# A change to a kernel

A Trainium2 kernel in raw Bass. Each change is traced through the code before it is run; then its result is given, and at the end why.

## The inputs

From the reference program:

~~~python
D_MODEL = 2048
BATCH = 1
SEQ = 512
DEPTH = 2
CTX_LEN = 256
GRID_W = 64
D_MIX = D_MODEL
POOL_WIDTH = D_MIX // 4
POOL_WINDOWS = (2, 4, 8, 16)
POOL_GROUPS = 4
FNET_WIDTH = D_MIX // 4
FNET_HEADS = 4
MLA_HEADS = 8
QK_NOPE_DIM = 128
QK_ROPE_DIM = 64
QK_HEAD_DIM = QK_NOPE_DIM + QK_ROPE_DIM
V_HEAD_DIM = 128
MLA_WIDTH = MLA_HEADS * V_HEAD_DIM
Q_LORA_RANK = D_MODEL // 4
KV_LORA_RANK = D_MODEL // 4
N_FREQ_PER_AXIS = QK_ROPE_DIM // 4
ROPE_THETA = 10000.0
EPS = 1e-6
Q_BLOCK = 128
SM_SCALE = QK_HEAD_DIM ** -0.5
OFF_POOL = 0
OFF_POOL_GATE = OFF_POOL + POOL_WIDTH
OFF_FNET = OFF_POOL_GATE + POOL_WIDTH
OFF_FNET_GATE = OFF_FNET + FNET_WIDTH
OFF_CQ = OFF_FNET_GATE + FNET_WIDTH
OFF_CKV = OFF_CQ + Q_LORA_RANK
OFF_KROPE = OFF_CKV + KV_LORA_RANK
OFF_MLA_GATE = OFF_KROPE + QK_ROPE_DIM
D_IN = OFF_MLA_GATE + MLA_WIDTH
kernel_name = 'hybrid_pool_fnet_mla_diffusion_block'
_drawn_inputs = setup_inputs
def setup_inputs(seed: int = 0) -> dict:
    key = jax.random.key(seed)
    ks = jax.random.split(key, 20)
    f32 = jnp.float32
    nrm = lambda k, shape, s: jax.random.normal(k, shape, f32) * s
    gpc = POOL_WIDTH // POOL_GROUPS
    gfc = FNET_WIDTH // FNET_HEADS
    return {
        'x': nrm(ks[0], (BATCH, SEQ, D_MODEL), 1.0),
        'c': nrm(ks[1], (BATCH, D_MODEL), 1.0),
        'ctx': nrm(ks[2], (BATCH, CTX_LEN, D_MODEL), 1.0),
        'c_ctx': nrm(ks[3], (D_MODEL,), 1.0),
        'norm_w': 1.0 + nrm(ks[4], (DEPTH, D_MODEL), 0.02),
        'w_ada': nrm(ks[5], (DEPTH, D_MODEL, 3 * D_MODEL), 0.5 * D_MODEL ** -0.5),
        'b_ada': nrm(ks[6], (DEPTH, 3 * D_MODEL), 0.02),
        'w_in': nrm(ks[7], (DEPTH, D_MODEL, D_IN), D_MODEL ** -0.5),
        'pool_w': nrm(ks[8], (DEPTH, POOL_GROUPS, gpc, gpc), gpc ** -0.5),
        'pool_scale': 1.0 + nrm(ks[9], (DEPTH, POOL_WIDTH), 0.1),
        'fnet_w': nrm(ks[10], (DEPTH, FNET_HEADS, gfc, gfc), gfc ** -0.5),
        'q_norm_w': 1.0 + nrm(ks[11], (DEPTH, Q_LORA_RANK), 0.02),
        'w_uq': nrm(ks[12], (DEPTH, Q_LORA_RANK, MLA_HEADS * QK_HEAD_DIM), Q_LORA_RANK ** -0.5),
        'kv_norm_w': 1.0 + nrm(ks[13], (DEPTH, KV_LORA_RANK), 0.02),
        'w_ukv': nrm(ks[14], (DEPTH, KV_LORA_RANK, MLA_HEADS * (QK_NOPE_DIM + V_HEAD_DIM)), KV_LORA_RANK ** -0.5),
        'q_head_norm_w': 1.0 + nrm(ks[15], (DEPTH, QK_HEAD_DIM), 0.02),
        'k_head_norm_w': 1.0 + nrm(ks[16], (DEPTH, QK_HEAD_DIM), 0.02),
        'w_out': nrm(ks[17], (DEPTH, D_MIX, D_MODEL), D_MIX ** -0.5),
    }
def setup_inputs(seed=0):
    import zlib
    import numpy as np
    out = dict(_drawn_inputs(seed))
    spreads = {}
    factors = {'ctx': 8.0,
     'c_ctx': 3.013,
     'norm_w': 8.0,
     'b_ada': 4.193,
     'pool_scale': 4.31,
     'q_norm_w': 8.0,
     'w_uq': 4.451,
     'kv_norm_w': 8.0,
     'q_head_norm_w': 8.0,
     'k_head_norm_w': 8.0}
    for name, (base, spread) in spreads.items():
        noise = np.random.default_rng([zlib.crc32(name.encode()), seed]).standard_normal(out[name].shape)
        drawn = base * np.exp(spread * noise) if base else spread * noise
        out[name] = __import__('jax').numpy.asarray(drawn.astype(out[name].dtype))
    for name, factor in factors.items():
        out[name] = (out[name] * factor).astype(out[name].dtype)
    return out
~~~

## The kernel

This version passes the check below. Parts that the changes do not touch are left out, as marked.

~~~python
from contextlib import ExitStack
import numpy as np
import concourse.bass as bass
from concourse import mybir
F32 = mybir.dt.float32
F32R = mybir.dt.float32r
ALU = mybir.AluOpType
ACT = mybir.ActivationFunctionType
AX_X = mybir.AxisListType.X
P = 128
D_MODEL = 2048
SEQ = 512
CTX = 256
TOK = SEQ + CTX
DEPTH = 2
KT = D_MODEL // P
GRID_W = 64
GROUPS = 4
# ... lines 19 to 28 left out
LT = SEQ // P
SLOT_N = 256
COL_POOL, COL_POOL_GATE, COL_FNET, COL_FNET_GATE = 0, 512, 1024, 1536
COL_CQ, COL_CKV, COL_KROPE, COL_MLA_GATE = 2048, 2560, 3072, 3136
PR_ADA, PR_NORM, PR_POOL, PR_QN, PR_KVN = 0, 48, 64, 68, 72
PR_QH, PR_QHR, PR_KH, PR_KHR, PR_N = 76, 77, 78, 79, 80
T_GATE, T_POOL, T_FNET, T_CQ, T_CKV, T_KROPE, T_MLA = 0, 8, 12, 16, 20, 24, 25
MM_IN = 33
class Link:
    def __init__(self, engine, sem, base=0):
        self.engine, self.sem, self.base, self.n = engine, sem, base, 0
# ... lines 40 to 43 left out
def build(nc, x, c, ctx, c_ctx, norm_w, w_ada, b_ada, w_in, pool_w, pool_scale, fnet_w, q_norm_w,
# ... lines 45 to 50 left out
    with ExitStack() as stack:
        def sb(name, n):
            return stack.enter_context(nc.sbuf_tensor(name, [P, n], F32))
        def sem(name):
            return stack.enter_context(nc.semaphore(name))
        def per_layer(name):
            return [sem(f"{name}{l}") for l in range(DEPTH)]
        def pair(name):
            return [[sem(f"{name}{l}_{b}") for b in range(2)] for l in range(DEPTH)]
        base = (nc.sbuf_base + 63) // 64 * 64
        HALF = KT * TOK
        R_N, W_N, WH_N, C_N, F_N = 2 * HALF, 2 * KT * SLOT_N, 2 * KT * P, (2 * RT + 1) * TOK, 7424
        W_AT, WH_AT, C_AT, F_AT = R_N, R_N + W_N, R_N + W_N + WH_N, R_N + W_N + WH_N + C_N
        sb("regions", R_N + W_N + WH_N + C_N + F_N + 16)
        def place(name, at, n, dt=F32):
            return nc.alloc_sbuf_tensor_at(name, [P, n], dt, offset=base + 4 * at)
        R_, W_ = place("r_region", 0, R_N), place("w_region", W_AT, W_N)
        C_, F_ = place("c_region", C_AT, C_N), place("f_region", F_AT, F_N)
        def view(region, at, n, k=None):
            v = region[:, at:at + n]
            return v if k is None else v.rearrange("p (k n) -> p k n", k=k)
# ... lines 72 to 75 left out
        w_slot = [view(W_, b * KT * SLOT_N, KT * SLOT_N, KT) for b in range(2)]
        w_lo_ = place("w_lo", W_AT, W_N, F32R)
        w_lo = [view(w_lo_, b * KT * SLOT_N, KT * SLOT_N, KT) for b in range(2)]
        w_hi_ = place("w_hi", WH_AT, WH_N, F32R)
        w_hi = [view(w_hi_, b * KT * P, KT * P, KT) for b in range(2)]
# ... lines 81 to 90 left out
        pad_u = view(C_, 3072, PW)
        win = [view(C_, 3072 + PW, PW), view(C_, 3072 + 2 * PW, PW)]
# ... lines 93 to 100 stand in the diff
        sq_t = [view(F_, 3840 + b * TOK, TOK) for b in range(2)]
        n_diag = view(F_, 5376, TOK)
        o_nat = [view(F_, 6144 + b * 512, 512, LT) for b in range(2)]
        pos_lat = view(F_, 0, 2 * LT * SEQ).rearrange("p (s k n) -> p s k n", s=2, k=LT)
        pos_ctx = view(F_, 4096, 2 * 2 * CTX).rearrange("p (s k n) -> p s k n", s=2, k=2)
        chan = view(F_, 5120, 256)
        chan_w = view(F_, 5376, GROUPS * 256, GROUPS)
        fw = view(F_, 6400, GROUPS * P)
        pw = view(F_, 6912, GROUPS * P, GROUPS)
        f_u = [view(C_, 3072 + b * TOK, TOK) for b in range(2)]
        f_ab = view(C_, 4608, TT * 256, TT)
        kr_w = view(F_, 0, KT * P, KT)
        kr_lo = view(place("kr_lo", F_AT, KT * P, F32R), 0, KT * P, KT)
# ... lines 114 to 139 left out
        sel = sb("sel", 2)
        rope = sb("rope", TOK)
        c_in = sb("c_in", 2 * KT)
        par = [sb(f"par{l}", PR_N) for l in range(DEPTH)]
# ... lines 144 to 152 left out
        ada_v = [a[:, :].rearrange("p (t j) -> p t j", t=2) for a in ada]
        gain_v = [g[:, :].rearrange("p (t j) -> p t j", t=2) for g in gain]
        ps = [stack.enter_context(nc.psum_tensor(f"ps{i}", [P, 1024], F32)) for i in range(4)]
        A, B, C, D = ps
# ... lines 157 to 162 left out
        s_adw = [sem(f"s_adw{b}") for b in range(4)]
        s_ada_mm, s_ada_row, s_ada_col, s_ada_b = sem("s_ada_mm"), sem("s_ada_row"), sem("s_ada_col"), sem("s_ada_b")
        s_gain = sem("s_gain")
        s_spill = sem("s_spill")
        s_link = sem("s_link")
        s_sqt, s_sqa = per_layer("s_sqt"), per_layer("s_sqa")
# ... lines 169 to 174 stand in the diff
        s_fab = per_layer("s_fab")
        s_kw, s_kws, s_ukr, s_krsq = map(sem, ("s_kw", "s_kws", "s_ukr", "s_krsq"))
# ... lines 177 to 187 left out
        s_whi, s_wlo = sem("s_whi"), sem("s_wlo")
# ... lines 189 to 202 left out
        SPLITS = MM_IN + KT
        N_CONST = 6
        N_PAR = 2 * (5 + 2 * 6)
        def q_tok(l):
            return TOK if l < DEPTH - 1 else SEQ
# ... lines 208 to 211 left out
        def at_of(n):
            return n - 1 if n > T_KROPE else n
        def w_cols(w, j):
# ... lines 215 to 220 stand in the diff
        def _(sp):
            for dst, src in ((ident[:, :], k_ident), (dup[:, :], k_dup), (sel[:, :], k_sel), (rope[:, :], k_rope),
                             (c_in[:, 0:KT], c.rearrange("a (p k) -> (a p) k", k=KT)),
                             (c_in[:, KT:2 * KT], c_ctx.rearrange("(p k) -> p k", k=KT))):
                sp.dma_start(dst, src).then_inc(s_const, 16)
            for t in range(TT):
                if t >= 2:
                    sp.wait_ge(s_xt, 4 * (t - 1))
                src = x[0, t * P:(t + 1) * P, :] if t < LT else ctx[0, (t - LT) * P:(t - LT + 1) * P, :]
                sp.dma_start(x_nat[t % 2], src).then_inc(s_xn[t % 2], 16)
            def ada_load(l, i, s):
                src = w_ada[l].rearrange("(p k) n -> p k n", k=KT)
                sp.dma_start(ada_slot[s], src[:, (s % 2) * 8:(s % 2) * 8 + 8, bass.ds((2 * i + s // 2) * 512, 512)])\
# ... lines 234 to 248 stand in the diff
                    if m >= 2:
# ... lines 250 to 267 stand in the diff
                    load_in(12 + j, COL_MLA_GATE + j * SLOT_N, done, j % 2)
                sp.wait_ge(s_mm[l], 31)
                for k in range(RT):
                    src_v = w_ukv[l, k * P:(k + 1) * P, :].rearrange("p (h n) -> p h n", h=HEADS)[:, :, NOPE:]
                    sp.dma_start(v_w[:, k, :].rearrange("p (h n) -> p h n", h=HEADS), src_v).then_inc(s_w[l][0], 16)
                def head_load(hd, b):
                    sp.dma_start(wq[b][:, :, 0:HEAD],
                                 w_uq[l].rearrange("(k p) n -> p k n", p=P)[:, :, bass.ds(hd * HEAD, HEAD)]).then_inc(s_wh[b], 16)
                    sp.dma_start(wk[b],
                                 w_ukv[l].rearrange("(k p) n -> p k n", p=P)[:, :, bass.ds(hd * (NOPE + VDIM), NOPE)])\
                      .then_inc(s_wh[b], 16)
                sp.wait_ge(s_mm[l], MM_IN)
                for b in range(2):
                    head_load(b, b)
                with sp.Fori(1, HEADS // 2) as i:
                    for b in range(2):
                        sp.wait_ge(s_pkn, HEADS * l + 2 * i + b - 1)
                        head_load(2 * i + b, b)
                src_o = w_out[l].rearrange("(k p) n -> p k n", p=P)
                sp.wait_ge(s_pkn, HEADS * (l + 1))
                sp.dma_start(w_slot[0], src_o[:, :, 0:SLOT_N]).then_inc(s_w[l][0], 16)
                sp.wait_ge(s_pv, HEADS * (l + 1))
                sp.dma_start(w_slot[1], src_o[:, :, SLOT_N:2 * SLOT_N]).then_inc(s_w[l][1], 16)
                with sp.Fori(1, 4) as i:
                    for b in range(2):
                        sp.wait_ge(s_cmm[l], 4 * i + 2 * b - 2)
                        sp.dma_start(w_slot[b], src_o[:, :, bass.ds((2 * i + b) * SLOT_N, SLOT_N)]).then_inc(s_w[l][b], 16)
        @block.gpsimd
        def _(pool):
# ... lines 297 to 314 left out
            pool.dma_start(xt_dram[0].rearrange("(k p) t -> p k t", p=P), h).then_inc(s_spill, 16)
            for l in range(DEPTH):
# ... lines 317 to 329 stand in the diff
                for b in range(2):
                    pool.wait_ge(s_gst[b], 80 * l + 16)
                def group_in(g):
                    if g < GROUPS:
                        pool.dma_start(inv[g % 2], k_inv[:, g * TOK:(g + 1) * TOK]).then_inc(s_inv[g % 2], 16)
                    pool.dma_start(gate_in[g % 2][:, 0:nt], gate_dram[l][g * P:(g + 1) * P, 0:nt]).then_inc(s_gin[g % 2], 16)
# ... lines 336 to 341 stand in the diff
                        pool.wait_ge(s_fg, GROUPS * l + g - GROUPS + 1)
                    pool.dma_start(mix_dram[l][g * P:(g + 1) * P, 0:nt], gate_in[g % 2][:, 0:nt]).then_inc(s_mst[g % 2], 16)
# ... lines 344 to 387 left out
                def tile_out(i, b, load_next):
                    n = 4 * i + b
                    if l == 0:
                        pool.wait_ge(s_xnew[0], n + 1)
                        pool.dma_start(xt_dram[1][bass.ds(n * P, P), :], xt[b]).then_inc(s_xst[b], 16)
# ... lines 393 to 397 left out
                    if load_next:
                        pool.dma_start(xt[b][:, 0:nt], xt_dram[l][bass.ds(n * P + 4 * P, P), 0:nt]).then_inc(s_xin[b], 16)
# ... lines 400 to 417 left out
        def _(act):
            def copy(o, i):
                return nc.scalar.activation(o, i, ACT.Copy)
# ... lines 421 to 424 left out
            for t in range(2):
                nc.scalar.activation(cond[:, :, t], c_in[:, t * KT:(t + 1) * KT], ACT.Silu).then_inc(s_cond, 1)
# ... lines 427 to 433 left out
            def stream_square(k, b):
                square(sq_t[b], h[:, bass.ds(k, 1), :].rearrange("p a t -> p (a t)")).then_inc(s_sqt[0], 1)
            stream_square(0, 0)
            stream_square(1, 1)
            with act.Fori(1, KT // 2) as i:
# ... lines 439 to 441 left out
            def ada_copy(i, b):
                act.wait_ge(s_ada_mm, 4 * i + 2 * b + 2)
# ... lines 444 to 450 stand in the diff
            for l in range(DEPTH):
                nq = q_tok(l)
                qt_n = q_tiles(l)
                act.wait_ge(s_ncol, l + 1)
                nc.scalar.activation(root[:, 0:TT], A[:, 0:TT], ACT.Sqrt, bias=eps[:, 0:1], scale=1.0 / D_MODEL).then_inc(s_nroot, 1)
                act.wait_ge(s_gain, 2 * (l + 1))
                def split(n):
                    at = at_of(n)
                    if n == T_KROPE:
                        act.wait_ge(s_kws, 2 * (l + 1))
                        copy(w_hi[0], kr_w).then_inc(s_whi, 1)
                        return
                    if at % 2 == 0:
                        act.wait_ge(s_w[l][at % 4 // 2], 16 * (at // 4) + 16)
                    copy(w_hi[n % 2], w_cols(w_slot, at % 4)).then_inc(s_whi, 1)
# ... lines 466 to 468 left out
                for k in range(KT):
                    act.wait_ge(s_hx, 2 * (KT * l + k + 1))
# ... lines 471 to 476 stand in the diff
                        if at % 2 == 0:
                            act.wait_ge(s_w[l][at // 2], 16 * i + 16 + 16 * ((j + 1) // 4))
                        copy(w_hi[at % 2], w_cols(w_slot, at)).then_inc(s_whi, 1)
# ... lines 480 to 493 stand in the diff
                        act.wait_ge(s_pmm, (l + 1) * GROUPS)
                    else:
                        act.wait_ge(s_fpos, GROUPS * l + g)
                    copy(f_ab[:, 0:4, :], C[:, :].rearrange("p (t n) -> p t n", t=4)).then_inc(s_fab[l], 1)
                    if l == 0:
                        copy(f_ab[:, 4:6, :], D[:, 0:512].rearrange("p (t n) -> p t n", t=2)).then_inc(s_fab[l], 1)
                for j in range(GROUPS):
# ... lines 501 to 504 left out
                    if j == 0:
                        act.wait_ge(s_pl[l], GROUPS * len(seqs_of(l)))
# ... lines 507 to 512 stand in the diff
                    n = nq if j < RT else TOK
                    if j < 2 * RT - 1:
# ... lines 515 to 521 left out
                    copy(ckk[:, j, 0:n], ps[j % 2][:, 0:n]).then_inc(s_ev[l], 1)
# ... lines 523 to 527 left out
                act.wait_ge(s_mm[l], T_KROPE + 1)
# ... lines 529 to 561 left out
                copy(kr, A[:, 0:TOK]).then_inc(s_kr, 1)
                def latent_high(j):
                    n = nq if j < RT else TOK
                    act.wait_ge(s_cn, 2 * RT * l + j + 1)
                    copy((cq_hi, ckv_hi)[j // RT][:, j % RT, 0:n], ckk[:, j, 0:n]).then_inc(s_chi, 1)
                def query_weights_high(p, b):
                    act.wait_ge(s_sw, 2 * HEADS * l + 2 * p + 2)
                    copy(wq_hi, wq[b]).then_inc(s_wqh, 1)
                def key_weights_high(b):
                    copy(wk_hi, wk[b]).then_inc(s_wqh, 1)
                for j in range(RT):
                    latent_high(j)
                for t in range(TT):
                    act.wait_ge(s_vmm, TT * l + t + 1)
                    copy(v_all[:, t, :], (B, A)[t % 2][:, :]).then_inc(s_v, 1)
                    if t == 1:
                        query_weights_high(0, 0)
                def queries(p, b):
                    act.wait_ge(s_pqn, HEADS * l + p + 1)
                    square(sq_q[:, 0:nq], C[:, 0:nq]).then_inc(s_eqn, 1)
# ... lines 582 to 604 left out
                def attend(hd, b, proj, more=True):
                    p, pb = hd + 1, 1 - b
                    def exp(q):
                        lo = 0 if q < LT else SEQ
# ... lines 609 to 674 left out
                for hd in range(HEADS):
                    act.wait_ge(s_om, HEADS * l + hd + 1)
                    copy(act_hi[:, 8 + hd, 0:nq], h[:, 8 + hd, 0:nq]).then_inc(s_ghi, 1)
                act.wait_ge(s_vh, HEADS * (l + 1))
                for k in range(2 * GROUPS):
                    if k in (0, 6):
                        act.wait_ge(s_mi[k // 6], 16 * (l + 1))
                    copy(act_hi[:, k, 0:nq], h[:, k, 0:nq]).then_inc(s_mhi, 1)
                def out_tile(i, j, first=False, last=False):
# ... lines 684 to 692 left out
                    else:
# ... lines 694 to 696 left out
                        copy(o_nat[j % 2], (C, D)[j % 2][:, 0:512].rearrange("p (t n) -> p t n", t=LT)).then_inc(s_oev, 1)
# ... lines 698 to 705 left out
        def _(dve):
            link = Link(dve, s_link)
            tt, ts, stt = nc.vector.tensor_tensor, nc.vector.tensor_scalar, nc.vector.scalar_tensor_tensor
            nc.vector.memset(cond, 0.0).then_inc(s_zero, 1)
# ... lines 710 to 712 left out
            with dve.Fori(0, TT // 2) as i:
                for g in range(0, 8, 2):
                    dve.wait_ge(s_xt, 8 * i + g + 1)
                    nc.vector.tensor_copy(h[:, 4 * (g % 4):4 * (g % 4) + 4, bass.ds((2 * i + g // 4) * P, P)],
                                          bank(g % 4).rearrange("p (k t) -> p k t", k=4)).then_inc(s_xt_dve, 1)
            dve.wait_ge(s_part, 2)
            for l in range(DEPTH):
                nc.vector.tensor_copy(par[l][:, :], ps[2 + l][:, 0:PR_N]).then_inc(s_parc, 1)
            dve.wait_ge(s_parc, 2)
            for b in range(2):
# ... lines 723 to 725 left out
                tt(sq, sq, sq_t[b], ALU.add).then_inc(s_sqa[0], 1)
            with dve.Fori(1, KT // 2) as i:
                for b in range(2):
# ... lines 729 to 746 stand in the diff
                dve.wait_ge(s_nroot, l + 1)
                link(nc.vector.reciprocal(inv_root[:, 0:TT], root[:, 0:TT]))
# ... lines 749 to 753 left out
                def w_low(n):
                    at = at_of(n)
                    dve.wait_ge(s_whi, SPLITS * l + n + 1)
                    if n == T_KROPE:
                        tt(kr_lo, kr_w, w_hi[0].bitcast(F32), ALU.subtract).then_inc(s_wlo, 1)
                    else:
                        tt(w_cols(w_lo, at % 4), w_cols(w_slot, at % 4), w_hi[n % 2].bitcast(F32), ALU.subtract).then_inc(s_wlo, 1)
                def stream_low(k):
                    dve.wait_ge(s_hhi, 2 * (KT * l + k + 1))
                    for t, (a, n) in enumerate(streams):
                        stt(act_lo[:, k, a:a + n], h[:, k, a:a + n], ada[l][:, t * 48 + k:t * 48 + k + 1], hi_f32[:, k, a:a + n],
                            ALU.add, ALU.subtract).then_inc(s_h, 1)
                w_low(0)
                dve.wait_ge(s_nrb, l + 1)
                for k in range(KT):
                    if l > 0 and k % 4 == 0:
                        dve.wait_ge(s_xr[k // 4], 16)
                    for t, (a, n) in enumerate(streams):
                        stt(h[:, k, a:a + n], h[:, k, a:a + n], gain[l][:, t * KT + k:t * KT + k + 1], D[:, a:a + n],
                            ALU.mult, ALU.mult).then_inc(s_hx, 1)
                    if k >= 2:
# ... lines 775 to 785 stand in the diff
                seqs = seqs_of(l)
                width = PW if l == 0 else LAT0 + SEQ + PAD
                def pool_gate(g):
                    dve.wait_ge(s_pmm, GROUPS * l + g + 1)
                    dve.wait_ge(s_gin[g % 2], 64 * l + 16 * (g // 2) + 16)
                    stt(gate_in[g % 2][:, 0:nq], D[:, 0:nq], par[l][:, PR_POOL + g:PR_POOL + g + 1], gate_in[g % 2][:, 0:nq],
# ... lines 792 to 797 stand in the diff
                    for k, (a, n, at) in enumerate(seqs):
                        ins = nc.vector.tensor_copy(pad_u[:, at:at + n], ps[g % 2][:, a:a + n])
# ... lines 800 to 806 left out
                    link(tt(dst[:, 1:width], src[:, 0:width - 1], src[:, 1:width], ALU.add))
                    lo = 1
                    for lev in range(g):
# ... lines 810 to 812 left out
                        link(tt(dst[:, a:e], src[:, a - step:e - step], src[:, a + step:e + step], ALU.add))
# ... lines 814 to 816 left out
                    for a, n, at in seqs:
                        link(tt(pooled[:, a:a + n], dst[:, at:at + n], inv[g % 2][:, a:a + n], ALU.mult))
                    for k, (a, n, at) in enumerate(seqs):
# ... lines 820 to 825 stand in the diff
                for g in range(GROUPS):
                    dve.wait_ge(s_fpos, GROUPS * l + g + 1)
                    dve.wait_ge(s_gin[g % 2], 64 * l + 16 * (g // 2) + 48)
                    tt(gate_in[g % 2][:, 0:nq], D[:, 0:nq], gate_in[g % 2][:, 0:nq], ALU.mult).then_inc(s_fg, 1)
                    w_low(T_CQ + g)
                for n in range(T_CKV, T_MLA + 1):
                    w_low(n)
                dve.wait_ge(s_mm[l], T_KROPE + 1)
                stt(u_kr, A[:, 0:TOK], par[l][:, PR_KHR:PR_KHR + 1], rope[:, :], ALU.mult, ALU.mult).then_inc(s_ukr, 1)
                w_low(T_MLA + 1)
                n_tmp = 0
                for j in range(2 * RT):
                    if j % RT:
# ... lines 839 to 843 left out
                        tt(acc[:, 0:n], acc[:, 0:n], sq_c[n_tmp % 2][:, 0:n], ALU.add).then_inc(s_csa, 1)
# ... lines 845 to 864 left out
                def latent_low(j):
# ... lines 866 to 869 left out
                    tt(ckk_lo[:, j, 0:n], ckk[:, j, 0:n], (cq_hi, ckv_hi)[j // RT][:, j % RT, 0:n].bitcast(F32),
                       ALU.subtract).then_inc(s_clo, 1)
                def query_weights_low(p, b):
                    dve.wait_ge(s_wqh, 2 * HEADS * l + 2 * p + 1)
                    tt(wq_lo[b], wq[b], wq_hi.bitcast(F32), ALU.subtract).then_inc(s_wql, 1)
                def key_weights_low(p, b):
                    dve.wait_ge(s_wqh, 2 * HEADS * l + 2 * p + 2)
                    tt(wk_lo[b], wk[b], wk_hi.bitcast(F32), ALU.subtract).then_inc(s_wql, 1)
                def queries_low(p, b):
                    dve.wait_ge(s_eqn, 2 * HEADS * l + 2 * p + 2)
                    stt(qn_lo[b][:, 0:nq], C[:, 0:nq], par[l][:, PR_QH:PR_QH + 1], qn_hi[b][:, 0:nq].bitcast(F32),
                        ALU.mult, ALU.subtract).then_inc(s_qnl, 1)
                for j in range(RT):
                    latent_low(j)
                def rotary(p, b):
                    dve.wait_ge(s_pqr, HEADS * l + p + 1)
                    stt(qr[b][:, 0:nq], C[:, 0:nq], par[l][:, PR_QHR:PR_QHR + 1], rope[:, 0:nq], ALU.mult, ALU.mult).then_inc(s_eqr, 1)
                    dve.wait_ge(s_esr, HEADS * l + p + 1)
                    dve.wait_ge(s_eqn, 2 * HEADS * l + 2 * p + 2)
                    tt(sq_q[0:ROPE, 0:nq], sq_q[0:ROPE, 0:nq], sq_r[0:ROPE, 0:nq], ALU.add).then_inc(s_addq, 1)
                    dve.wait_ge(s_qrh, HEADS * l + p + 1)
                    tt(qr_lo[b][:, 0:nq], qr[b][:, 0:nq], qr_hi[b][:, 0:nq].bitcast(F32), ALU.subtract).then_inc(s_qrl, 1)
# ... lines 892 to 984 left out
                for k in range(2 * GROUPS):
                    dve.wait_ge(s_mhi, 2 * GROUPS * l + k + 1)
                    tt(act_lo[:, k, 0:nq], h[:, k, 0:nq], hi_f32[:, k, 0:nq], ALU.subtract).then_inc(s_mlo, 1)
                if l == 0:
                    link(nc.vector.memset(sq, 0.0))
                def out_tile(i, j, first=False, last=False):
# ... lines 991 to 997 left out
                    stt(xt[j][:, 0:SEQ], src[:, 0:SEQ], ada[l][:, bass.ds(n + 2 * KT, 1)], xt[j][:, 0:SEQ],
                        ALU.mult, ALU.add).then_inc(s_xnew[l], 1)
                    if not (last and j >= 2):
                        out_low(i + (j + 2) // 4, (j + 2) % 4)
                    if l == 0:
# ... lines 1003 to 1005 left out
                        tt(sq, sq, sq_t[j % 2], ALU.add).then_inc(s_sqa[1], 1)
# ... lines 1007 to 1014 left out
        def _(pe):
            mm, tr = nc.tensor.matmul, nc.tensor.transpose
# ... lines 1017 to 1035 left out
            def ada_chunk(i, b, first=False):
                if not first:
                    pe.wait_ge(s_ada_row, 2 * i + b - 1)
                for hf in range(2):
                    s = 2 * b + hf
                    pe.wait_ge(s_adw[s], 16 * i + 16)
                    for k in range(8):
                        q = k % 4
                        ins = mm(C[32 * q:32 * q + 32, b * 512:(b + 1) * 512], cond[:, 8 * hf + k, :], ada_slot[s][:, k, :],
                                 start=(hf == 0 and k < 4), stop=(hf == 1 and k >= 4))
                    ins.then_inc(s_ada_mm, 1)
                pe.wait_ge(s_ada_row, 2 * i + b + 1)
                if not first:
                    pe.wait_ge(s_ada_b, 4 * i + 2 * b - 2)
                for j in range(4):
                    ins = mm(D[:, b * 512 + 2 * j:b * 512 + 2 * j + 2], ada_row[b][:, j * P:(j + 1) * P], sel[:, :],
                             start=True, stop=True)
# ... lines 1053 to 1059 stand in the diff
                nq = q_tok(l)
                qt_n = q_tiles(l)
                pe.wait_ge(s_sqa[l], KT)
                for t in range(TT):
                    ins = mm(A[:, t:t + 1], sq[:, t * P:(t + 1) * P], ones[:, 0:1], start=True, stop=True)
# ... lines 1065 to 1071 stand in the diff
                def products(dst, hi, lo, k, ntok, first, last):
                    for c, (w, a_) in enumerate(((hi, act_hi), (hi, act_lo), (lo, act_hi))):
# ... lines 1074 to 1103 stand in the diff
                def fourier_channels(g):
                    n = T_FNET + g
                    pe.wait_ge(s_ev[l], GROUPS + g + 1)
                    if g == 0:
                        pe.wait_ge(s_cwc, (l + 1) * 2)
                    if g > 0:
                        pe.wait_ge(s_fab[l], g * (1 if l else 2))
                    for t in range(qt_n):
                        if t == LT:
                            pe.wait_ge(s_pg, (l + 1) * GROUPS)
                            if g > 0:
                                pe.wait_ge(s_fg, GROUPS * l + g)
                        dst = C[:, t * 256:(t + 1) * 256] if t < LT else D[:, (t - LT) * 256:(t - LT + 1) * 256]
                        ins = mm(dst, f_u[g % 2][:, t * P:(t + 1) * P], chan_w[:, g, :], start=True, stop=True)
                    ins.then_inc(s_fch, 1)
                def fourier_positions(g):
                    pe.wait_ge(s_fab[l], (g + 1) * (1 if l else 2))
                    pe.wait_ge(s_pg, (l + 1) * GROUPS)
                    if g > 0:
                        pe.wait_ge(s_fg, GROUPS * l + g)
                    for a, n, first_t, n_t, tab in ((0, SEQ, 0, LT, pos_lat), (SEQ, CTX, LT, 2, pos_ctx))[:1 if l else 2]:
                        for t in range(n_t):
                            for s in range(2):
                                ins = mm(D[:, a:a + n], f_ab[:, first_t + t, s * P:(s + 1) * P], tab[:, s, t, :],
                                         start=(t == 0 and s == 0), stop=(t == n_t - 1 and s == 1))
                    ins.then_inc(s_fpos, 1)
                for g in range(GROUPS):
                    in_tile(T_POOL + g, nq)
                    if g >= 1:
                        pool_product(g - 1)
                for m in range(GROUPS + 2):
# ... lines 1135 to 1140 stand in the diff
                        fourier_channels(m - 1)
                for n in range(T_CQ + 2, T_KROPE):
                    in_tile(n, nq if n < T_CKV else TOK)
                in_tile(T_KROPE, TOK)
# ... lines 1145 to 1148 left out
                for t in range(qt_n):
                    mm(D[:, TT - qt_n + t:TT - qt_n + t + 1], sq_q[:, t * P:(t + 1) * P], ones[:, 0:1], start=True, stop=True)
                for t in range(TT):
                    ins = mm(D[:, TT + t:TT + t + 1], sq_k[:, t * P:(t + 1) * P], ones[:, 0:1], start=True, stop=True)
# ... lines 1153 to 1213 left out
                def attend(hd, b, proj, more=True):
# ... lines 1215 to 1228 left out
                    def turn(q):
# ... lines 1230 to 1232 left out
                        at = 0 if q <= LT else 512
# ... lines 1234 to 1306 left out
def shape_tables():
# ... lines 1308 to 1321 left out
    chan = np.concatenate([cc, sc], axis=1).astype(np.float32)
# ... lines 1323 to 1331 left out
    sel = np.zeros((P, 2), np.float32)
# ... lines 1333 to 1354 left out
~~~

## The check

Each version is built for the chip and then run in the instruction-level simulator with its race detector on. The run must end, and the outputs must be finite and agree with the reference within bounds. A version can fail by a data race, a semaphore race, a deadlock, NaN or inf, wrong values, a read of memory that it has not written, or a refusal by the build. The simulator fills memory that was never written with NaN and refuses most reads of bytes that still belong to an earlier tile.

## Change 1, to the kernel above

~~~diff
--- before.py
+++ after.py
@@ -93,8 +93,10 @@
         pooled = view(C_, 3072 + 3 * PW, TOK)
         x_nat = [view(R_, 8192 + b * D_MODEL, D_MODEL) for b in range(2)]
         ada_row = [view(F_, b * 512, 512) for b in range(2)]
-        cond = view(F_, 1024, KT * 32, KT)
+        cond = view(F_, 6400, KT * 32, KT)
         ada_slot = [view(W_, 0, 4096, 8), view(W_, 4096, 4096, 8), view(R_, 0, 4096, 8), view(R_, 4096, 4096, 8)]
+        ada_part = [view(F_, b * 2048, 2048, 4) for b in range(2)]
+        ada_row1 = view(F_, 4608, 512)
         par_row = [view(F_, 6144 + l * P, P) for l in range(DEPTH)]
         xt = [view(F_, b * TOK, TOK) for b in range(4)]
         sq = view(F_, 3072, TOK)
@@ -169,6 +171,7 @@
         s_h = sem("s_h")
         s_ncol, s_nroot, s_ndiag, s_nrb, s_hx = map(sem, ("s_ncol", "s_nroot", "s_ndiag", "s_nrb", "s_hx"))
         s_w, s_mm, s_ev = pair("s_w"), per_layer("s_mm"), per_layer("s_ev")
+        s_pw = sem("s_pw")
         s_tab, s_inv = per_layer("s_tab"), [sem(f"s_inv{b}") for b in range(2)]
         s_pl, s_pmm, s_pg = per_layer("s_pl"), sem("s_pmm"), sem("s_pg")
         s_cw, s_cwc, s_fch, s_fpos, s_fg = map(sem, ("s_cw", "s_cwc", "s_fch", "s_fpos", "s_fg"))
@@ -215,6 +218,10 @@
             return w[j // 2][:, :, (j % 2) * P:(j % 2) * P + P]
         def seqs_of(l):
             return ((0, SEQ, LAT0), (SEQ, CTX, CTX0))[:1 if l else 2]
+        def ada_cols(i):
+            return D[:, 960 + 8 * (i % 2):968 + 8 * (i % 2)]
+        ADA_CHUNKS = 3 * D_MODEL // 512
+        ADA_0 = 2 * ADA_CHUNKS
         W_OUT = (16 * (8 + RT), 16 * 8)
         block = stack.enter_context(nc.Block())
         @block.sync
@@ -234,15 +241,13 @@
                   .then_inc(s_adw[s], 16)
             for s in range(4):
                 ada_load(0, 0, s)
-            for i in range(1, 2):
+            for s in range(4):
+                sp.wait_ge(s_ada_mm, s + 1)
+                ada_load(0, 1, s)
+            with sp.Fori(2, 6) as i:
                 for s in range(4):
                     sp.wait_ge(s_ada_mm, 4 * i + s - 3)
                     ada_load(0, i, s)
-            for l in range(DEPTH):
-                with sp.Fori(2 - 2 * l, 6) as i:
-                    for s in range(4):
-                        sp.wait_ge(s_ada_mm, 24 * l + 4 * i + s - 3)
-                        ada_load(l, i, s)
             for l in range(DEPTH):
                 src = w_in[l].rearrange("(k p) n -> p k n", p=P)
                 def load_in(m, col, done, b):
@@ -250,18 +255,29 @@
                         sp.wait_ge(s_mm[l], done)
                     sp.dma_start(w_slot[b], src[:, :, bass.ds(col, SLOT_N)]).then_inc(s_w[l][b], 16)
                 if l == 0:
-                    sp.wait_ge(s_ada_mm, 24 * DEPTH)
+                    sp.wait_ge(s_ada_mm, ADA_0)
                 else:
                     sp.wait_ge(s_cmm[l - 1], KT - 2)
                 load_in(0, COL_POOL_GATE, 0, 0)
                 if l > 0:
                     sp.wait_ge(s_cmm[l - 1], KT)
                 load_in(1, COL_POOL_GATE + SLOT_N, 0, 1)
-                load_in(2, COL_FNET_GATE, 2, 0)
-                load_in(3, COL_FNET_GATE + SLOT_N, 4, 1)
-                for m, col in ((4, COL_POOL), (6, COL_FNET), (8, COL_CQ), (10, COL_CKV)):
-                    load_in(m, col, 2 * m - 2, 0)
-                    load_in(m + 1, col + SLOT_N, 2 * m, 1)
+                cols = [COL_POOL_GATE, COL_POOL_GATE + SLOT_N, COL_FNET_GATE, COL_FNET_GATE + SLOT_N]
+                for col in (COL_POOL, COL_FNET, COL_CQ, COL_CKV):
+                    cols += [col, col + SLOT_N]
+                if l == 0:
+                    src_a = w_ada[1].rearrange("(p k) n -> p k n", k=KT)
+                    sp.wait_ge(s_ncol, 1)
+                    for i in range(ADA_CHUNKS):
+                        for q in range(4):
+                            if q == 2 and i % 2 == 0 and i >= 2:
+                                m = i // 2 + 1
+                                load_in(m, cols[m], 2 * m - 2, m % 2)
+                            if 4 * i + q >= 2:
+                                sp.wait_ge(s_ada_mm, ADA_0 + 4 * i + q - 1)
+                            sp.dma_start(ada_part[q % 2], src_a[:, 4 * q:4 * q + 4, i * 512:(i + 1) * 512]).then_inc(s_adw[q % 2], 16)
+                for m in range(7 if l == 0 else 2, 12):
+                    load_in(m, cols[m], 2 * m - 2, m % 2)
                 sp.wait_ge(s_fpos, (l + 1) * GROUPS)
                 sp.dma_start(kr_w[:, :, 0:ROPE], src[:, :, COL_KROPE:COL_KROPE + ROPE]).then_inc(s_kw, 16)
                 for j, done in enumerate((22, 24, 27, 29)):
@@ -317,13 +333,18 @@
                 nt = q_tok(l)
                 rows = gate_dram[l].rearrange("(k p) t -> p k t", p=P)
                 pool.wait_ge(s_nrb, l + 1)
-                pool.dma_start(pw, pool_w[l].rearrange("g c d -> c g d")).then_inc(s_tab[l], 16)
-                pool.dma_start(fw.rearrange("p (g d) -> p g d", g=GROUPS), fnet_w[l].rearrange("g c d -> c g d")).then_inc(s_tab[l], 16)
-                pool.dma_start(chan, k_chan).then_inc(s_tab[l], 16)
-                for s in range(2):
-                    pool.dma_start(pos_lat[:, s], k_pos_lat[s].rearrange("(k p) n -> p k n", p=P)).then_inc(s_tab[l], 16)
-                    if l < DEPTH - 1:
-                        pool.dma_start(pos_ctx[:, s], k_pos_ctx[s].rearrange("(k p) n -> p k n", p=P)).then_inc(s_tab[l], 16)
+                pool.dma_start(pw, pool_w[l].rearrange("g c d -> c g d")).then_inc(s_pw, 16)
+                def fourier_tables():
+                    pool.dma_start(fw.rearrange("p (g d) -> p g d", g=GROUPS), fnet_w[l].rearrange("g c d -> c g d")).then_inc(s_tab[l], 16)
+                    pool.dma_start(chan, k_chan).then_inc(s_tab[l], 16)
+                    if l == 0:
+                        pool.wait_ge(s_ada_col, 2 * ADA_CHUNKS)
+                    for s in range(2):
+                        pool.dma_start(pos_lat[:, s], k_pos_lat[s].rearrange("(k p) n -> p k n", p=P)).then_inc(s_tab[l], 16)
+                        if l < DEPTH - 1:
+                            pool.dma_start(pos_ctx[:, s], k_pos_ctx[s].rearrange("(k p) n -> p k n", p=P)).then_inc(s_tab[l], 16)
+                if l > 0:
+                    fourier_tables()
                 for b in range(2):
                     pool.wait_ge(s_gact, 8 * l + 4 * b + 4)
                     pool.dma_start(rows[:, 4 * b:4 * b + 4, 0:nt], gate_out[:, 4 * b:4 * b + 4, 0:nt]).then_inc(s_gst[b], 16)
@@ -336,6 +357,9 @@
                 group_in(0)
                 group_in(1)
                 for g in range(2 * GROUPS):
+                    if g == 2 and l == 0:
+                        pool.wait_ge(s_ada_mm, ADA_0 + 4 * ADA_CHUNKS)
+                        fourier_tables()
                     if g < GROUPS:
                         pool.wait_ge(s_pg, GROUPS * l + g + 1)
                     else:
@@ -444,7 +468,7 @@
                 copy(ada_row[b], C[:, b * 512:(b + 1) * 512]).then_inc(s_ada_row, 1)
             ada_copy(0, 0)
             ada_copy(0, 1)
-            with act.Fori(1, 12) as i:
+            with act.Fori(1, ADA_CHUNKS // 2) as i:
                 for b in range(2):
                     act.wait_ge(s_ada_col, 2 * i + b - 1)
                     ada_copy(i, b)
@@ -471,6 +495,9 @@
                     for t, (a, n) in enumerate(((0, SEQ), (SEQ, CTX))):
                         nc.scalar.activation(act_hi[:, k, a:a + n], h[:, k, a:a + n], ACT.Identity,
                                              bias=ada[l][:, t * 48 + k:t * 48 + k + 1]).then_inc(s_hhi, 1)
+                def ada_row_copy(i, b):
+                    act.wait_ge(s_ada_mm, ADA_0 + 4 * i + 4)
+                    copy(ada_row1, C[:, b * 512:(b + 1) * 512]).then_inc(s_ada_row, 1)
                 with act.Fori(0, 2) as i:
                     for j in range(4):
                         at = (j + 1) % 4
@@ -480,14 +507,14 @@
                         act.wait_ge(s_mm[l], 4 * i + j + 1)
                         nc.scalar.activation(gate_out[:, bass.ds(4 * i + j, 1), 0:nq].rearrange("p a t -> p (a t)"),
                                              ps[j % 2][:, 0:nq], ACT.Silu).then_inc(s_gact, 1)
+                        if l == 0:
+                            ada_row_copy(4 * i + j, j % 2)
                 for n in range(T_POOL, T_FNET):
                     if n > T_POOL:
                         act.wait_ge(s_ev[l], n - T_POOL)
                     split(n + 1)
-                act.wait_ge(s_cw, l + 1)
-                for s in range(2):
-                    copy(chan_w[:, :, s * P:(s + 1) * P], C[:, s * 512:(s + 1) * 512].rearrange("p (g d) -> p g d", g=GROUPS))\
-                        .then_inc(s_cwc, 1)
+                    if l == 0:
+                        ada_row_copy(n, n % 2)
                 def fourier_ab(g):
                     act.wait_ge(s_fch, GROUPS * l + g + 1)
                     if g == 0:
@@ -507,6 +534,11 @@
                     if j >= 2:
                         act.wait_ge(s_fch, GROUPS * l + j - 1)
                     copy(f_u[j % 2][:, 0:nq], ps[j % 2][:, 0:nq]).then_inc(s_ev[l], 1)
+                    if j == 0:
+                        act.wait_ge(s_cw, l + 1)
+                        for s in range(2):
+                            copy(chan_w[:, :, s * P:(s + 1) * P], C[:, s * 512:(s + 1) * 512].rearrange("p (g d) -> p g d", g=GROUPS))\
+                                .then_inc(s_cwc, 1)
                     if j >= 1:
                         fourier_ab(j - 1)
                 for j in range(2 * RT):
@@ -729,18 +761,19 @@
                     dve.wait_ge(s_sqt[0], 2 * i + b + 1)
                     dve.wait_ge(s_sqa[0], 2 * i + b)
                     tt(sq, sq, sq_t[b], ALU.add).then_inc(s_sqa[0], 1)
-            for l in range(DEPTH):
-                with dve.Fori(0, 6) as i:
-                    for b in range(2):
-                        dve.wait_ge(s_ada_col, 12 * l + 2 * i + b + 1)
-                        for t in range(2):
-                            tt(ada_v[l][:, t, bass.ds(8 * i + 4 * b, 4)],
-                               D[:, b * 512:b * 512 + 8].rearrange("p (j t) -> p t j", t=2)[:, t],
-                               par[l][:, bass.ds(8 * i + 4 * b, 4)], ALU.add).then_inc(s_ada_b, 1)
-                dve.wait_ge(s_ada_b, 24 * (l + 1))
+            def ada_gain(l):
                 for t in range(2):
                     stt(gain_v[l][:, t], ada_v[l][:, t, KT:2 * KT], 1.0, par[l][:, PR_NORM:PR_NORM + KT],
                         ALU.add, ALU.mult).then_inc(s_gain, 1)
+            with dve.Fori(0, ADA_CHUNKS // 2) as i:
+                for b in range(2):
+                    dve.wait_ge(s_ada_col, 2 * i + b + 1)
+                    for t in range(2):
+                        tt(ada_v[0][:, t, bass.ds(8 * i + 4 * b, 4)],
+                           D[:, b * 512:b * 512 + 8].rearrange("p (j t) -> p t j", t=2)[:, t],
+                           par[0][:, bass.ds(8 * i + 4 * b, 4)], ALU.add).then_inc(s_ada_b, 1)
+            dve.wait_ge(s_ada_b, ADA_0)
+            ada_gain(0)
             for l in range(DEPTH):
                 nq = q_tok(l)
                 qt_n = q_tiles(l)
@@ -775,11 +808,15 @@
                         stream_low(k - 2)
                 stream_low(KT - 2)
                 stream_low(KT - 1)
-                with dve.Fori(0, 2) as i:
-                    for j in range(4):
-                        at = (j + 1) % 4
-                        dve.wait_ge(s_whi, SPLITS * l + 2 + 4 * i + j)
-                        tt(w_cols(w_lo, at), w_cols(w_slot, at), w_hi[at % 2].bitcast(F32), ALU.subtract).then_inc(s_wlo, 1)
+                def ada_add(i):
+                    dve.wait_ge(s_ada_col, ADA_CHUNKS + i + 1)
+                    for t in range(2):
+                        tt(ada_v[1][:, t, 4 * i:4 * i + 4], ada_cols(i).rearrange("p (j t) -> p t j", t=2)[:, t],
+                           par[1][:, 4 * i:4 * i + 4], ALU.add).then_inc(s_ada_b, 1)
+                for n in range(T_POOL):
+                    w_low(n + 1)
+                    if l == 0 and n > 0:
+                        ada_add(n - 1)
                 for b in range(2):
                     dve.wait_ge(s_gst[b], 80 * l + 16)
                 link(nc.vector.memset(pad_u, 0.0))
@@ -792,6 +829,8 @@
                         ALU.mult, ALU.mult).then_inc(s_pg, 1)
                 for g in range(GROUPS):
                     w_low(T_POOL + g + 1)
+                    if l == 0:
+                        ada_add(T_POOL + g - 1)
                     dve.wait_ge(s_mm[l], T_POOL + g + 1)
                     if g >= 1:
                         dve.wait_ge(s_pl[l], g * len(seqs))
@@ -820,6 +859,10 @@
                         ins = tt(pooled[:, a:a + n], pooled[:, a:a + n], pad_u[:, at:at + n], ALU.subtract)
                         ins.then_inc(s_pl[l], 1)
                 w_low(T_FNET + 1)
+                if l == 0:
+                    ada_add(ADA_CHUNKS - 1)
+                    dve.wait_ge(s_ada_b, ADA_0 + 2 * ADA_CHUNKS)
+                    ada_gain(1)
                 pool_gate(GROUPS - 1)
                 w_low(T_FNET + 2)
                 w_low(T_FNET + 3)
@@ -1053,7 +1096,7 @@
                 ins.then_inc(s_ada_col, 1)
             ada_chunk(0, 0, first=True)
             ada_chunk(0, 1, first=True)
-            with pe.Fori(1, 12) as i:
+            with pe.Fori(1, ADA_CHUNKS // 2) as i:
                 for b in range(2):
                     ada_chunk(i, b)
             for l in range(DEPTH):
@@ -1065,7 +1108,7 @@
                 ins.then_inc(s_ncol, 1)
                 pe.wait_ge(s_ndiag, (l + 1) * TT)
                 if l == 0:
-                    pe.wait_ge(s_ada_b, 48)
+                    pe.wait_ge(s_ada_b, ADA_0)
                 for a, n in parts(TOK):
                     ins = mm(D[:, a:a + n], ones[:, :], n_diag[:, a:a + n], start=True, stop=True)
                 ins.then_inc(s_nrb, 1)
@@ -1074,30 +1117,50 @@
                         for a, n in parts(ntok):
                             ins = mm(dst[:, a:a + n], w[:, k, :], a_[:, k, a:a + n], start=(first and c == 0), stop=(last and c == 2))
                     return ins
-                def tile(hi, lo, b_ps, ntok, first=False):
+                def ada_quarter(i, q):
+                    pe.wait_ge(s_adw[q % 2], 16 * (ADA_0 // 4) + 32 * i + 16 * (q // 2) + 16)
+                    for k in range(4):
+                        ins = mm(C[32 * k:32 * k + 32, (i % 2) * 512:(i % 2) * 512 + 512], cond[:, 4 * q + k, :], ada_part[q % 2][:, k, :],
+                                 start=(q == 0), stop=(q == 3))
+                    ins.then_inc(s_ada_mm, 1)
+                def ada_turn(i):
+                    pe.wait_ge(s_ada_row, ADA_CHUNKS + i + 1)
+                    if i >= 1:
+                        pe.wait_ge(s_ada_b, ADA_0 + 2 * i)
+                    if i > T_POOL:
+                        pe.wait_ge(s_pg, i - T_POOL)
+                    for j in range(4):
+                        ins = mm(ada_cols(i)[:, 2 * j:2 * j + 2], ada_row1[:, j * P:(j + 1) * P], sel[:, :], start=True, stop=True)
+                    ins.then_inc(s_ada_col, 1)
+                def tile(hi, lo, b_ps, ntok, first=False, chunk=None):
                     for k in range(KT):
                         if first:
                             pe.wait_ge(s_h, 2 * KT * l + 2 * k + 2)
                         ins = products(ps[b_ps], hi, lo, k, ntok, k == 0, k == KT - 1)
+                        if l == 0 and chunk is not None:
+                            if k % 4 == 2 and chunk < ADA_CHUNKS:
+                                ada_quarter(chunk, k // 4)
+                            if k == 8 and 1 <= chunk <= ADA_CHUNKS:
+                                ada_turn(chunk - 1)
                     ins.then_inc(s_mm[l], 1)
                 pe.wait_ge(s_wlo, SPLITS * l + 1)
-                tile(w_hi[0], w_cols(w_lo, 0), 0, nq, first=True)
+                tile(w_hi[0], w_cols(w_lo, 0), 0, nq, first=True, chunk=0)
                 for n in range(1, 8):
                     pe.wait_ge(s_wlo, SPLITS * l + n + 1)
-                    tile(w_hi[n % 2], w_cols(w_lo, n % 4), n % 2, nq)
+                    tile(w_hi[n % 2], w_cols(w_lo, n % 4), n % 2, nq, chunk=n)
                 def in_tile(n, ntok):
                     pe.wait_ge(s_wlo, SPLITS * l + n + 1)
                     if n == T_KROPE + 2:
                         pe.wait_ge(s_krsq, l + 1)
-                    tile(w_hi[n % 2], kr_lo if n == T_KROPE else w_cols(w_lo, at_of(n) % 4), n % 2, ntok)
-                pe.wait_ge(s_tab[l], 16 * (7 if l == 0 else 5))
-                for s in range(2):
-                    ins = mm(C[:, s * 512:(s + 1) * 512], chan[:, s * P:(s + 1) * P], fw, start=True, stop=True)
-                ins.then_inc(s_cw, 1)
+                    tile(w_hi[n % 2], kr_lo if n == T_KROPE else w_cols(w_lo, at_of(n) % 4), n % 2, ntok, chunk=n)
                 def pool_product(g):
                     pe.wait_ge(s_pl[l], (g + 1) * (1 if l else 2))
-                    if g > 0:
+                    if g == 0:
+                        pe.wait_ge(s_pw, 16 * (l + 1))
+                    else:
                         pe.wait_ge(s_pg, GROUPS * l + g)
+                    if l == 0:
+                        pe.wait_ge(s_ada_b, ADA_0 + 2 * (T_POOL + g + 1))
                     for a, n in parts(nq):
                         ins = mm(D[:, a:a + n], pw[:, g, :], pooled[:, a:a + n], start=True, stop=True)
                     ins.then_inc(s_pmm, 1)
@@ -1135,6 +1198,10 @@
                     in_tile(T_FNET + m, nq)
                     if m == 0:
                         pool_product(GROUPS - 1)
+                        pe.wait_ge(s_tab[l], 16 * (6 if l == 0 else 4))
+                        for s in range(2):
+                            ins = mm(C[:, s * 512:(s + 1) * 512], chan[:, s * P:(s + 1) * P], fw, start=True, stop=True)
+                        ins.then_inc(s_cw, 1)
                     if m >= 2:
                         fourier_positions(m - 2)
                     if 1 <= m <= GROUPS:
~~~

### Trace

**Step 1. Hunks in order.**
- Views: `cond` moves to F_ words 6400..6912; new `ada_part` 0..2048 and 2048..4096; `ada_row1` 4608..5120.
- New `s_pw`, `ada_cols` (D columns 960..976), `ADA_CHUNKS` = 12, `ADA_0` = 24.
- SP: only layer 0's ada loads run up front; layer 1's go through `ada_part` on `s_adw[0..1]`, mixed with `load_in` m=2..6.
- Pool: `pw` goes on `s_pw`; the other tables move into `fourier_tables`, run at g=2 for layer 0.
- ACT: Fori ends at 6; `ada_row_copy` added; `chan_w` copies move to j=0.
- DVE: `ada_gain`, `ada_add`; the Fori of low splits becomes `w_low(1..8)`.
- PE: `ada_quarter` and `ada_turn` inside `tile`; the `s_cw` product moves after `pool_product(3)`; `s_tab` thresholds become 6 and 4.

**Step 2. Layer 0 ada counts.** PE runs chunks 0..11 with two increments each, so `s_ada_mm` = 24, `s_ada_row` = 12, `s_ada_col` = 12, `s_ada_b` = 24. The SP wait at i=1, `s + 1`, equals `4*i+s-3`. Each `s_adw[s]` receives 6 loads, which is 96. All of this agrees with `ADA_0`.

**Step 3. Can `cond` at 6400 be overwritten too soon?** `par_row` ends at 6400 and `pw` starts at 6912. `fw` is exactly 6400..6912. Its load follows `pool.wait_ge(s_ada_mm, ADA_0 + 4 * ADA_CHUNKS)`, which is 72, the last quarter. The last reader of `cond` has finished by then.

**Step 4. `ada_part` over old data.** It covers the old `ada_row`, `sq` and `sq_t[0]`. SP waits `s_ncol` ≥ 1. That matmul follows PE's `s_sqa` wait and all the ada transposes, and PE matmuls complete in program order. Other buffers of the pool phase cannot lie here: the old tables filled F_ 0..7424 throughout that phase, so `inv` and `gate_in` are elsewhere.

**Step 5. The `ada_part` ring.**
- Load i=0, q=2 waits 24+1, so quarter 0 is done.
- Load i=5, q=1 waits 24+20, so quarters 0..19 are done; its buffer held quarter 19.
- Load i=11, q=3 waits 70, so quarters 0..45 are done.
- PE waits 96+32i+16(q//2)+16: 112 first, and 96+352+16+16 = 480 last. Each semaphore gets 96+24·16 = 480. Only one load per buffer is in flight, so the counts cannot be met by another load.

**Step 6. Do the weight loads in that loop stall?** m = i//2+1 at i = 2, 4, 6, 8, 10 gives m = 2..6, waiting `s_mm` ≥ 2, 4, 6, 8, 10. At i=2 SP has already issued quarters 0 and 1 of chunk 2. The awaited tiles 0 and 1 need only chunks 0 and 1. Tile 4 is the first to use m=2. At i=10, m=6 waits for tiles 0..9 and serves tiles 12 and 13. The range 7..11 finishes the list with the old thresholds. No cycle appears.

**Step 7. C banks.** `ada_quarter` writes bank i%2 of C, each k in its own 32-partition quadrant, with start at q=0 and stop at q=3. The PSUM page of the Trainium skill says that clearing is per bank and quadrant, so the four groups are independent, and A or B groups open meanwhile use other banks. ACT copies chunk i after `ADA_0+4i+4`. Quarter (i+2, 0) follows turn i in tile i+1, which waited `ADA_CHUNKS + i + 1`. The first quarter follows layer 0's last `s_ada_row` wait. Read and overwrite are ordered.

**Step 8. There is only one `ada_row1`; does copy i+1 overtake turn i's read?** Within tile i+1 the quarters stand at k=2, 6, 10, 14 and turn i at k=8. Copy i+1 needs all four quarters, the last issued after the turn. It closes for every i up to 10, and copy 0 follows old `sq_t` use by way of `s_sqa` and `s_ncol`.

**Step 9. D bank 1 holds both `ada_cols` and D[:,512:768].**
- Turn 0 comes in tile 1. Tile 0 waited `s_h` up to 32, after DVE's last read of the broadcast norm.
- Turn 5 waits `s_ada_b` ≥ 34, so `ada_add` 0..4 are done.
- `pool_product(0)` waits 24+18 = 42, adds 0..8, exactly the turns issued by the end of tile 9.
- Turn 9 in tile 10 waits `s_pg` ≥ 1, so `pool_gate(0)` has read D.
- Turn 11 in tile 12 waits `s_pg` ≥ 3; `pool_product(3)` then waits 48.

Every PE write to the bank follows the DVE read before it. `ada_add` takes one PSUM and one SBUF input, which is legal on VectorE.

**Step 10. Do those waits cycle with DVE order?** DVE does `w_low(2)` before add 0. `w_hi` for tile 2 follows `ada_row_copy(0)`, which needs tile 0 only; add 0 needs tile 1, fed by `w_low(1)`. In loop g=1, add 8 needs turn 8 in tile 9, fed in g=0. Tile 10 needs `w_low(10)`, issued at the start of that loop before add 8. Where `pool_gate(g-1)` stands in loop g is left out; any place after `ada_add` supplies turn g+8 before the next loop's add. At the end `ada_add(11)` precedes `pool_gate(3)`, as the wait for 48 requires.

**Step 11. Pool queue at g=2.** Groups 0 and 1 are loaded beforehand; the calls for groups 2 and 3 are in left-out lines, as before, after the stores of g=0 and g=1. The wait for 72 needs tile 11 and `s_pg` ≥ 2. The wait for `s_ada_col` ≥ 24 needs turn 11 and `s_pg` ≥ 3. None needs a group beyond 3. `pos_lat` and `pos_ctx` then cover `ada_part` and `ada_row1` after their last reads. `chan` at 5120..5376 touches neither.

**Step 12. Moved `chan_w`.** PE waits 96 on `s_tab[0]`: fw, chan and four position loads. Layer 1 waits 64 for four. Turn 11 waited all 24 row copies, so C is free. ACT copies at j=0 after `s_cw`, and `fourier_channels(0)` waits `s_cwc`. Could ACT block `w_low(13)`, which add 11 follows? The split for tile 13 would be in left-out lines 501..504, ahead of the moved copies in j=0, so it would not be stuck behind `s_cw`. `pool_product(0)` has its own `s_pw` wait for `pw`.

**Step 13. Does layer 1 see its gain?** `ada_gain(1)` follows `s_ada_b` ≥ 48 and raises `s_gain` to 4. ACT waits 4 before its splits, and DVE's `w_low(0)` waits on a split, so its later gain reads are ordered even without the left-out lines. Should a left-out DVE line wait for 4 in layer 0, a stall would follow; none is printed.

**Step 14. Replaced DVE loop.** Old wait 2+4i+j equals n+1 for n = 4i+j+1. The slots match: `at_of(n) % 4` is (j+1)%4. Adds 0..6, then 7..10, then 11 each run once.

**Step 15. Weighing.** No fault is found in the printed lines. The riskiest new access is `ada_cols` in D's second bank beside the pool products; `pe.wait_ge(s_pg, i - T_POOL)` and the `s_ada_b` wait in `pool_product` close it. The remaining doubt lies in left-out lines. The forecast is a pass.

Verdict before the run: it passes the check (chance of passing: 86 in 100).

### Result

The version passed the check.

## Why change 1 passed

A near version failed with a data race:

~~~text
RaceCondition: Single-core race (core 0)
WRITE(f_region_52) without proper synchronization with prior op WRITE(f_region_52) which is Activation instruction #108, but this WRITE is only synchronized with Activation instructions through #106. The current op is SDMA packets on SWDGE queue 0 (qPoolDynamic) engines 0,1,2,3,4,5,6,7,8,9,10,11,12,13,14,15 (#53 on engine 0).
Prior Instruction I-1234 : ACT Activation wait:S[s_ada_mm]>=72 out=[dt.float32@f_region_52_set+4608:[[7424, 128], [1, 512]]] in=[dt.float32@ps2_set+512:[[1024, 128], [1, 512]], 0, 1, 0] func=ActivationFunctionType.Copy  update:S[s_ada_row]++1
[cut]
~~~

From that version to this one:

~~~diff
--- before.py
+++ after.py
@@ -338,4 +338,6 @@
                     pool.dma_start(fw.rearrange("p (g d) -> p g d", g=GROUPS), fnet_w[l].rearrange("g c d -> c g d")).then_inc(s_tab[l], 16)
                     pool.dma_start(chan, k_chan).then_inc(s_tab[l], 16)
+                    if l == 0:
+                        pool.wait_ge(s_ada_col, 2 * ADA_CHUNKS)
                     for s in range(2):
                         pool.dma_start(pos_lat[:, s], k_pos_lat[s].rearrange("(k p) n -> p k n", p=P)).then_inc(s_tab[l], 16)
~~~

The tightest place is the reuse of `ada_row1`, F_ words 4608..5120. `pos_ctx` starts at 4096 with 1024 words, so its s=1 half is exactly 4608..5120.

Pool starts `fourier_tables()` after `pool.wait_ge(s_ada_mm, ADA_0 + 4 * ADA_CHUNKS)`, which is 24+48 = 72. The last row copy waits for the same value: `ADA_0 + 4 * i + 4` at i=11 is 72. That count proves the last quarter done. It says nothing of the copy into `ada_row1` or of PE's read of it.

The near version lacks `pool.wait_ge(s_ada_col, 2 * ADA_CHUNKS)`. Its message names the ACT Copy waiting `s_ada_mm>=72` and writing at `f_region_52_set+4608`, against an SWDGE write ordered only through Activation #106, while the copy is #108. The DMA's destination is not printed. Likely it is `pos_ctx[:, 1]`: `fw` and `chan` start at 6400 and 5120, and `pos_lat` ends at 4096.

Here the threshold is 24, raised by turn 11, which itself waits `s_ada_row` ≥ 24. So copy 11 and its read are both over before the position tables are issued. The rule, from the code and the message: a wait must cover the last access to the bytes, not the event that access also waits for.

On a chip. No chip run of this version is shown, and a pass in the simulator leaves that open.

The trace in hindsight. Step 11 decided the real risk: it cites `s_ada_col` ≥ 24 and puts the position tables after the last reads of `ada_part` and `ada_row1`. Step 15 named the D bank as riskiest instead; the near run shows trouble at `ada_row1`.

Steps 10, 11, 12 and 13 rest partly on left-out lines: the place of `pool_gate(g-1)`, the loads of groups 2 and 3, the split for tile 13, and a possible early gain wait. The pass settles these for the simulator: nothing stalled or raced.

To carry over. When a DMA refills a staging buffer at a new point in the program, check that its wait covers the buffer's last write and last read; a semaphore value that the last writer also waits for orders nothing between the two.
